# A change to a kernel

A Trainium2 kernel in Tile. Each change is traced through the code before it is run; then its result is given, and at the end why.

## The inputs

From the reference program:

~~~python
D_MODEL = 1024
BATCH = 1
SEQ = 512
DEPTH = 1
D_MIX = D_MODEL
D_LRU = D_MIX // 2
LRU_BLOCKS = 8
LRU_BLOCK = D_LRU // LRU_BLOCKS
CONV_WIDTH = 4
LRU_C = 8.0
N_HEADS = 8
N_KV_HEADS = 2
GQA_GROUP = N_HEADS // N_KV_HEADS
HEAD_DIM = (D_MIX - D_LRU) // N_HEADS
D_ATTN = N_HEADS * HEAD_DIM
WINDOW = 128
BLOCK_Q = 128
D_FF = 2816
RMS_EPS = 1e-6
D_IN = 2 * D_LRU + (N_HEADS + 2 * N_KV_HEADS) * HEAD_DIM
MASK_VALUE = -1e30
kernel_name = "hybrid_rglru_swa_sink_macaron"
_drawn_inputs = setup_inputs
def setup_inputs(seed: int = 0) -> dict:
    key = jax.random.key(seed)
    ks = jax.random.split(key, 32)
    f32 = jnp.float32
    def nrm(k, shape, scale):
        return jax.random.normal(k, shape, f32) * scale
    def gain(k, n):
        return 1.0 + 0.05 * jax.random.normal(k, (DEPTH, n), f32)
    u = jax.random.uniform(ks[13], (DEPTH, D_LRU), f32, 0.9, 0.999)
    return {
        "x": jax.random.normal(ks[0], (BATCH, SEQ, D_MODEL), f32),
        "ffn1_pre_g": gain(ks[1], D_MODEL),
        "ffn1_w_gu": nrm(ks[2], (DEPTH, D_MODEL, 2 * D_FF), D_MODEL ** -0.5),
        "ffn1_w_down": nrm(ks[3], (DEPTH, D_FF, D_MODEL), D_FF ** -0.5),
        "ffn1_post_g": gain(ks[4], D_MODEL),
        "mix_pre_g": gain(ks[5], D_MODEL),
        "w_in": nrm(ks[6], (DEPTH, D_MODEL, D_IN), D_MODEL ** -0.5),
        "conv_w": nrm(ks[7], (DEPTH, CONV_WIDTH, D_LRU), CONV_WIDTH ** -0.5),
        "conv_b": nrm(ks[8], (DEPTH, D_LRU), 0.01),
        "w_rg": nrm(ks[9], (DEPTH, LRU_BLOCKS, LRU_BLOCK, LRU_BLOCK), LRU_BLOCK ** -0.5),
        "b_rg": nrm(ks[10], (DEPTH, D_LRU), 0.01),
        "w_ig": nrm(ks[11], (DEPTH, LRU_BLOCKS, LRU_BLOCK, LRU_BLOCK), LRU_BLOCK ** -0.5),
        "b_ig": nrm(ks[12], (DEPTH, D_LRU), 0.01),
        "lru_lambda": jnp.log(u) - jnp.log1p(-u),
        "sinks": nrm(ks[14], (DEPTH, N_HEADS), 1.0),
        "g_lru_out": gain(ks[15], D_LRU),
        "g_attn_out": gain(ks[16], D_ATTN),
        "w_o": nrm(ks[17], (DEPTH, D_MIX, D_MODEL), D_MIX ** -0.5),
        "mix_post_g": gain(ks[18], D_MODEL),
        "ffn2_pre_g": gain(ks[19], D_MODEL),
        "ffn2_w_gu": nrm(ks[20], (DEPTH, D_MODEL, 2 * D_FF), D_MODEL ** -0.5),
        "ffn2_w_down": nrm(ks[21], (DEPTH, D_FF, D_MODEL), D_FF ** -0.5),
        "ffn2_post_g": gain(ks[22], D_MODEL),
    }
def setup_inputs(seed=0):
    import zlib
    import numpy as np
    out = dict(_drawn_inputs(seed))
    spreads = {}
    factors = {'conv_b': 2.778, 'b_rg': 39.638, 'b_ig': 28.127, 'ffn2_post_g': 3.582}
    for name, (base, spread) in spreads.items():
        noise = np.random.default_rng([zlib.crc32(name.encode()), seed]).standard_normal(out[name].shape)
        drawn = base * np.exp(spread * noise) if base else spread * noise
        out[name] = __import__('jax').numpy.asarray(drawn.astype(out[name].dtype))
    for name, factor in factors.items():
        out[name] = (out[name] * factor).astype(out[name].dtype)
    return out
~~~

## The kernel

This version passes the check below. Parts that the changes do not touch are left out, as marked.

~~~python
from contextlib import ExitStack
import concourse.bass as bass
import concourse.tile as tile
from concourse import mybir
from concourse.masks import make_identity
from concourse._compat import with_exitstack
F32 = mybir.dt.float32
F32R = mybir.dt.float32r
U8 = mybir.dt.uint8
AF = mybir.ActivationFunctionType
ALU = mybir.AluOpType
AX = mybir.AxisListType
P = 128
T = 512
NB = T // P
D = 1024
KD = D // P
F = 2816
FC = F // P
C = 512
KC = C // P
HD = 64
# ... lines 23 to 29 stand in the diff
CLASSIC1, CLASSIC2 = 4, 6
SEVEN_DOWN1, SEVEN_DOWN2 = (4, 16), (6, 18)
PUMPS = [(2, 1)] * 8 + [(1, 1), (1, 0), (4, 0)]
FILLS = {1: 4, 2: 5, 4: 5, 5: 5, 7: 5}
WARM = 6
AHEAD = 4
LATE = 3
ROWS = [
    ("ffn1_post_g", KD), ("mix_pre_g", KD), ("mix_post_g", KD), ("ffn2_pre_g", KD),
    ("conv_w", 4 * KC), ("conv_b", KC), ("b_rg", KC), ("b_ig", KC), ("lru_lambda", KC),
    ("g_lru_out", KC), ("g_attn_out", KC),
]
class Weights:
    def __init__(self):
        self.raws, self.tiles, self.left, self.units = [], {}, [], []
        self.loaded = self.rounded = self.split = self.taken = 0
        self.ready, self.todo, self.owed = {}, [], []
    def raw(self, load):
        self.raws.append(load)
        self.left.append(0)
        return len(self.raws) - 1
    def unit(self, raw, cast, low, pre=None):
        self.units.append((raw, cast, low, pre))
        self.left[raw] += 1
    def load(self, n=1):
        for _ in range(n):
            self.load_one()
    def load_one(self):
        if self.loaded < len(self.raws):
            self.tiles[self.loaded] = self.raws[self.loaded]()
            self.loaded += 1
    def round(self):
        if self.rounded < len(self.units):
            raw, cast, _, pre = self.units[self.rounded]
            if pre:
                pre()
            self.ready[self.rounded] = cast(self.tiles[raw])
            self.rounded += 1
    def fill(self, n, early=False):
        while self.split < min(self.taken + n, len(self.units)):
            if self.rounded == self.split:
                self.round()
            raw, _, low, _ = self.units[self.split]
            low(self.tiles[raw], *self.ready[self.split])
            self.split += 1
            self.left[raw] -= 1
            if not self.left[raw]:
                if self.owed:
                    self.owed.pop(0)()
# ... lines 79 to 82 left out
    def later(self, n, fn, *args):
        self.todo.append((self.taken + n, fn, args))
    def take(self, ahead=AHEAD):
# ... lines 86 to 88 left out
        for i, fn, args in todo:
            if i <= self.taken:
                fn(*args)
            else:
                self.todo.append((i, fn, args))
        return self.ready.pop(self.taken - 1)
@with_exitstack
def tile_layer(ctx: ExitStack, tc: tile.TileContext, out: bass.AP, **ins: bass.AP):
    nc = tc.nc
    pe, dve, act, pool, sync = nc.tensor, nc.vector, nc.scalar, nc.gpsimd, nc.sync
    const = ctx.enter_context(tc.tile_pool(name="const", bufs=1))
    big = ctx.enter_context(tc.tile_pool(name="big", bufs=1))
    wpool = ctx.enter_context(tc.tile_pool(name="wpool", bufs=1))
    tmp = ctx.enter_context(tc.tile_pool(name="tmp", bufs=2))
    small = ctx.enter_context(tc.tile_pool(name="small", bufs=4))
    psum = ctx.enter_context(tc.tile_pool(name="psum", bufs=8, space=bass.MemoryType.PSUM))
    hbm = ctx.enter_context(tc.tile_pool(name="hbm", bufs=1, space=bass.MemoryType.DRAM))
    E = mybir.EngineType
    ctx.enter_context(tc.manual_schedule(engines={E.PE, E.DVE, E.Activation, E.Pool, E.SP}))
    ALL = slice(0, T)
    HALF = [slice(0, T // 2), slice(T // 2, T)]
    HALF_D = [slice(0, T), slice(T, D)]
    def bank(name):
# ... lines 112 to 117 stand in the diff
    w1, w2, w_in, w_o = ins["ffn1_w_gu"], ins["ffn2_w_gu"], ins["w_in"], ins["w_o"]
    def load_raw(srcs, nk, w, name):
        raw = wpool.tile([P, nk * w], F32, tag="raw", name=f"raw_{name}", bufs=NRAW).rearrange("p (k c) -> p k c", k=nk)
        o = 0
        for src in srcs:
            n = src.shape[1]
            sync.dma_start(raw[:, :, o:o + n], src.rearrange("(k p) c -> p k c", p=P))
            o += n
        return raw
    class Deferred:
        def tensor_sub(self, *args):
            self.args = args
        def run(self):
            dve.tensor_sub(*self.args)
    class Shared:
        parts = slice(0, KD // 2), slice(KD // 2, KD)
        def tensor_sub(self, lo, x, hi):
            for eng, ks in zip((dve, pool), self.parts):
                eng.tensor_sub(lo[:, ks], x[:, ks], hi[:, ks])
    deferred, shared = Deferred(), Shared()
    def w_tiles(nk, c, name):
        return (wpool.tile([P, nk, c], F32R, tag="whi", name=f"whi_{name}", bufs=NWS),
                wpool.tile([P, nk, c], F32R, tag="wlo", name=f"wlo_{name}", bufs=NWS))
# ... lines 141 to 155 left out
    def add_cols(src, c, nk, name, r0=0, low=(dve, dve)):
        return add_pair([src[0, r0 * P:(r0 + nk) * P, c * P:(c + 2) * P]], nk, f"{name}{c}_", low)
# ... lines 158 to 163 left out
    def add_quad(w_gu, f, name):
        half = slice(0, D // 2), slice(D // 2, D)
        srcs = [[w_gu[0, ks, o + f * P:o + (f + 2) * P] for o in (0, F)] for ks in half]
        rx, ry = (W.raw(lambda i=i: load_raw(srcs[i], 4, 4 * P, f"{name}{'xy'[i]}{f}_")) for i in range(2))
        gate, up = slice(0, 2 * P), slice(2 * P, 4 * P)
        a, c, b, d = (rx, gate), (rx, up), (ry, gate), (ry, up)
        def of(block):
            return W.tiles[block[0]][:, :, block[1]]
        def unit(block, n, pre=None):
            def cast(raw):
                assert ry < W.loaded
                hi, lo = w_tiles(4, 2 * P, f"{name}{n}{f}_")
# ... lines 176 to 189 left out
    def add_octo(w_gu, f, name):
# ... lines 191 to 193 left out
        rx, ry = ([W.raw(lambda half=half, q=q: load_raw(srcs(half, q), 2, 8 * P, f"{name}{'xy'[half]}{f}{q}_")) for q in range(2)] for half in range(2))
        gate, up = slice(0, T), slice(T, 2 * T)
        def of(block):
            return W.tiles[block[0]][:, :, block[1]]
        def unit(block, n, pre=None):
            def cast(raw):
                hi, lo = w_tiles(2, T, f"{name}{n}{f}_")
# ... lines 201 to 216 left out
    def add_seven_down(wd, f, name):
        rx, ry = (W.raw(lambda i=i: load_raw([wd[0, (f + k) * P:(f + k + 2) * P, HALF_D[i]] for k in (0, 2)], 2, D, f"{name}{'yx'[i]}d{f}_")) for i in (1, 0))
        first, second = HALF_D
        b11, b21, b12, b22 = (ry, first), (ry, second), (rx, first), (rx, second)
        def of(block):
            return W.tiles[block[0]][:, :, block[1]]
        def unit(block, n, pre=None):
            def cast(raw):
                hi, lo = w_tiles(2, T, f"{name}d{n}{f}_")
# ... lines 226 to 235 left out
        unit(b11, "p", combine(dve.tensor_add, b12, b12, b22))
        unit(b12, "q")
        unit(b21, "r", combine(dve.tensor_add, b12, b12, b11))
        unit(b12, "s", combine(dve.tensor_sub, b11, b12, b22))
        unit(b22, "t", combine(dve.tensor_add, b21, b12, b21))
        unit(b21, "u")
        unit(b11, "v")
# ... lines 243 to 261 left out
    for c in (0, 2):
        for add in add_cols(w_in, c, KD, "xl", 0, (dve, shared if c else dve)):
# ... lines 264 to 273 left out
    for c in (0, 2):
        for add in add_cols(w_in, KC + c, KD, "gt"):
# ... lines 276 to 300 left out
    xn = [[t2k(f"xn{b}{hf}") for hf in range(2)] for b in range(NB)]
    rows_t = t2k("rows")
# ... lines 303 to 307 left out
    for i in range(2):
        load_x(0, i)
        for o in (0, F):
            r = first_raw[o, i] = t2k(f"first{o}{i}").rearrange("p (k c) -> p k c", k=4)
# ... lines 312 to 315 left out
    n_rows = sum(n for _, n in ROWS)
# ... lines 317 to 341 left out
    half_g = const.tile([P, KD], F32, name="half_g")
    nsink = const.tile([P, 8], F32, name="nsink")
    def colrange(name):
        lo, n = col_of[name]
# ... lines 346 to 348 left out
    def make_cols():
# ... lines 350 to 352 left out
        dve.tensor_scalar(half_g, colrange("ffn1_post_g"), 0.5, None, op0=ALU.mult)
        dve.tensor_scalar(nsink, sinks, -1.0, None, op0=ALU.mult)
    def mm3(ps, w, k, x, start, stop):
        (hi, lo), (xh, xl) = w, x
        pe.matmul(ps, hi[:, k, :], xh, start=start, stop=False)
        pe.matmul(ps, hi[:, k, :], xl, start=False, stop=False)
        pe.matmul(ps, lo[:, k, :], xh, start=False, stop=stop)
# ... lines 360 to 367 left out
    def k_high(ws, banks, xs, sl, ks):
        for k in ks:
            xh = xs[k][0][:, sl]
            for (hi, lo), ps in zip(ws, banks):
                pe.matmul(ps[:, sl], hi[:, k, :], xh, start=k == 0, stop=False)
                pe.matmul(ps[:, sl], lo[:, k, :], xh, start=False, stop=False)
    def k_low(ws, banks, xs, sl):
        n = len(xs)
        for (hi, lo), ps in zip(ws, banks):
# ... lines 377 to 404 left out
    def stream():
        xs = [wpool.tile([P, 4 * T], F32, tag="raw", name=f"xT{i}", bufs=NRAW) for i in range(2)]
# ... lines 407 to 409 left out
    def x_parts(name):
        return [(t2k(f"xh_{name}{c}", F32R), t2k(f"xl_{name}{c}", F32R)) for c in range(KD)]
# ... lines 412 to 415 left out
    class Next:
        def __init__(self, name, pre=None, gain=None, dealt=False):
# ... lines 418 to 421 left out
            self.acc = tmp.tile([P, T], F32, tag="acc", name=f"acc_n{name}", bufs=3)
            self.rms = [InvRms([self.acc], mean_d, h, f"n{name}{h}") for h in range(2)]
            self.R = None
        def high(self, c, h):
            x_high(self.xs[c], xT[c][:, HALF[h]], col(self.pre, c), HALF[h])
        def low(self, c, h):
            x_low(self.xs[c], xT[c][:, HALF[h]], col(self.pre, c), HALF[h])
        def sum_squares(self, h):
            sl = HALF[h]
            for c in range(KD):
                if c == 0:
                    act.activation(self.acc[:, sl], xT[c][:, sl], AF.Square)
                else:
                    sq = square(xT[c][:, sl], sl, f"n{self.name}{c}{h}")
                    (dve if h else pool).tensor_add(self.acc[:, sl], self.acc[:, sl], sq)
        def stats(self):
            for h in range(2):
                self.rms[h].stats()
        def spread(self):
            if self.R is None:
                self.R = big.tile([P, T], F32, tag="R", name=f"R_{self.name}")
                for h in range(2):
                    act.copy(self.R[:, HALF[h]], self.rms[h].spread())
        def sums(self, k):
            n = f"{self.name}{k}"
            xa, xb, t13, t24 = (wt(f"{s}_{n}") for s in ("xa", "xb", "ta", "tb"))
            b11 = t2k(f"b11_{n}", F32R)
            highs = [t2k(f"{s}h_{n}", F32R) for s in ("b2", "t13", "t24")]
            l, r = HALF
            dealt = (lambda t: t.rearrange("p (t b) -> p b t", b=NB)) if self.dealt else lambda t: t
            for x, c in ((xa, k), (xb, k + 4)):
                dve.scalar_tensor_tensor(x.rearrange("p (b t) -> p b t", b=NB) if self.dealt else x, dealt(xT[c]), self.gain(c), dealt(self.R), op0=ALU.mult, op1=ALU.mult)
            act.copy(b11[:, l], xa[:, l])
            dve.tensor_sub(t13[:, l], xa[:, r], xa[:, l])
            dve.tensor_sub(t13[:, r], xb[:, r], xa[:, r])
            dve.tensor_sub(t24[:, l], xb[:, r], t13[:, l])
            dve.tensor_sub(t24[:, r], xb[:, l], t24[:, l])
            for h, x in zip(highs, (xb, t13, t24)):
                act.copy(h, x)
            self.made = n, xa, b11, highs, (xb, t13, t24)
        def lows(self, k):
            n, xa, b11, highs, xs = self.made
            l, r = HALF
            dve.tensor_sub(b11[:, r], xa[:, l], b11.bitcast(F32)[:, l])
            self.t["b11", k] = b11[:, l], b11[:, r]
            for s, h, x, names in zip(("b2", "t13", "t24"), highs, xs, (("b21", "b22"), ("t1", "t3"), ("t2", "t4"))):
                lo = t2k(f"{s}l_{n}", F32R)
                dve.tensor_sub(lo, x, h.bitcast(F32))
                for i, m in enumerate(names):
                    self.t[m, k] = h[:, HALF[i]], lo[:, HALF[i]]
    class Residual:
        def __init__(self, name, gain):
            self.name, self.gain, self.two = name, gain, False
            self.ys = [None] * KD
            self.acc, self.acc2 = (tmp.tile([P, T], F32, tag="acc", name=f"acc{i}_{name}", bufs=3) for i in "ab")
            self.rms = [InvRms([self.acc2], mean_d, h, f"{name}{h}") for h in range(2)]
        def chunk(self, c, ps, part=None, eng=pool, first=None):
            if part is not None:
                (dve.tensor_sub if c >= KD // 2 else dve.tensor_add)(part, ps, part)
            else:
                part = t2k(f"y_{self.name}{c}")
                dve.tensor_copy(part, ps)
            self.ys[c] = part
            self.two = self.two or eng is not pool
            acc = self.acc if eng is pool else self.acc2
            if (c == 0) if first is None else first:
                act.activation(acc, part, AF.Square)
            else:
                eng.tensor_add(acc, acc, square(part, ALL, f"{self.name}{c}"))
        def late(self, c, ps, part, h):
            sl = HALF[h]
            if part is not None:
                self.ys[c] = part
                (dve.tensor_sub if c >= KD // 2 else dve.tensor_add)(part[:, sl], ps[:, sl], part[:, sl])
            else:
                if self.ys[c] is None:
                    self.ys[c] = t2k(f"y_{self.name}{c}")
                dve.tensor_copy(self.ys[c][:, sl], ps[:, sl])
        def late_square(self, c, h):
            self.sq = square(self.ys[c][:, HALF[h]], HALF[h], f"{self.name}{c}{h}")
        def late_add(self, h, first):
            sl = HALF[h]
            if first and not self.two:
                dve.tensor_add(self.acc2[:, sl], self.acc[:, sl], self.sq)
                return
            if first:
                dve.tensor_add(self.acc2[:, sl], self.acc2[:, sl], self.acc[:, sl])
            dve.tensor_add(self.acc2[:, sl], self.acc2[:, sl], self.sq)
        def scale(self, c, h, bc):
            y = self.ys[c][:, HALF[h]]
            dve.scalar_tensor_tensor(y, y, self.gain(c), bc, op0=ALU.mult, op1=ALU.mult)
        def add(self, c, h):
            sl = HALF[h]
            (pool if c % 2 else dve).tensor_add(xT[c][:, sl], self.ys[c][:, sl], xT[c][:, sl])
    def boundary(res, late, xs, parts, nxt, name):
        for i, (c, w) in enumerate(late):
            b = product(w, xs, HALF[0], f"{name}y{c}0")
            res.late(c, b, parts and parts[c], 0)
            res.late_square(c, 0)
            res.late_add(0, i == 0)
            W.fill((2, 3, 3)[i])
        def steps(ks, h, bc):
            for k in ks:
                res.scale(k, h, bc)
            for k in ks:
                res.add(k, h)
# ... lines 528 to 530 left out
        def spread(h):
            bcs[h] = res.rms[h].spread()
# ... lines 533 to 536 left out
        hooks = [{}, {n // 2: res.rms[0].stats, n // 2 + 1: lambda: W.fill(4)}, {0: spread_a}]
        for i, (c, w) in enumerate(late):
            b = product(w, xs, HALF[1], f"{name}y{c}1", hooks[i])
            if i == LATE - 1:
                for k in (2, 3):
                    res.scale(k, 0, bcs[0])
                res.add(2, 0)
                res.add(3, 0)
                res.late_add(1, False)
            res.late(c, b, parts and parts[c], 1)
            if i == LATE - 1:
                nxt.high(2, 0)
            res.late_square(c, 1)
            if i == 0:
                res.late_add(1, True)
        res.scale(4, 0, bcs[0])
        res.late_add(1, False)
        nxt.high(3, 0)
        res.scale(5, 0, bcs[0])
        for k in (4, 5):
            res.add(k, 0)
        for k in (4, 5):
            nxt.high(k, 0)
        ws = [W.take(0) for _ in range(4)]
        banks = [bank(f"{name}n{i}") for i in range(4)]
        k_high(ws, banks, nxt.xs, HALF[0], range(0, 4))
        for k in (6, 7):
            res.scale(k, 0, bcs[0])
        for k in (6, 7):
            res.add(k, 0)
        res.rms[1].stats()
# ... lines 568 to 585 left out
    class Hidden:
# ... lines 587 to 595 left out
        def both(self, f, eng):
            eng.tensor_mul(self.u[f], self.u[f], self.g.pop(f))
        def split(self, f):
            us, n = self.u.pop(f), f"{self.name}{f}"
            hh, hl = t2k(f"hh{n}", F32R), t2k(f"hl{n}", F32R)
# ... lines 601 to 603 left out
        def high(self, name, x):
            hh = t2k(f"hh{name}", F32R)
            act.copy(hh, x)
            self.forms[name] = hh, x
        def low(self, name):
            hh, x = self.forms[name]
            hl = t2k(f"hl{name}", F32R)
# ... lines 611 to 637 left out
        def quad(self, f, last, ahead, seven_down=False, beside=lambda i: None):
            n = f"{self.name}{f}"
            l, r = HALF
            hs = None if seven_down else [(t2k(f"hh{n}{j}", F32R), t2k(f"hl{n}{j}", F32R)) for j in range(2)]
            def seven(b, form, first, ahead=AHEAD):
                hi, lo = W.take(ahead)
                for j in range(2):
                    o, js = b[:, HALF[j]], slice(j * P, (j + 1) * P)
                    for k in range(4):
                        xh, xl = self.nxt.t[form, k]
                        for i, (w, x) in enumerate(((hi, xh), (hi, xl), (lo, xh))):
                            pe.matmul(o, w[:, k, js], x, start=first and i + j + k == 0, stop=k == 3 and i == 2, skip_group_check=True)
            def low_parts(x, h):
# ... lines 651 to 653 left out
                def own(t):
                    return t.rearrange("p (t b) -> p b t", b=NB)[:, 2 * h:2 * h + 2] if self.nxt.dealt else t[:, HALF[h]]
# ... lines 656 to 662 left out
            def last_half():
                dve.tensor_mul(g1, g1, u4)
            A, D, B = (bank(f"{s}{n}") for s in "adb")
            p1, p7, u4 = (wt(f"{s}{n}") for s in ("p1", "p7", "u4"))
            u2, g1 = ((t2k if seven_down else wt)(f"{s}{n}") for s in ("u2", "g1"))
            seven(A, "b11", True)
# ... lines 669 to 673 left out
            act.copy(u2, A)
# ... lines 675 to 683 left out
            dve.tensor_add(u2, u2, D)
            dve.tensor_mul(u2, p1, u2)
            W.later(1, low_parts, u2, 0)
            beside(5)
            seven(A, "b22", False, ahead)
            act.activation(g1, A, AF.Silu)
            if last:
                last_half()
                low_parts(g1, 1)
            else:
                W.later(1, last_half)
                W.later(2, low_parts, g1, 1)
# ... lines 696 to 698 left out
        def octo(self, f, beside):
# ... lines 700 to 703 left out
            h_hbm = hbm.tile([4 * P, T], F32, name=f"h_{n}")
            def seven(b, form, first, i):
                for q in range(2):
                    hi, lo = W.take()
                    for tb in range(2):
                        blk = slice(tb * P, (tb + 1) * P)
                        for k in range(2):
                            xh, xl = self.nxt.t[form, 2 * q + k]
                            for j, (x, w) in enumerate(((xh, hi), (xl, hi), (xh, lo))):
                                pe.matmul(b[tb], x[:, blk], w[:, k, :], start=first and q + k + j == 0, stop=q + k == 2 and j == 2, skip_group_check=True)
                    did(i + q / 2)
            def each(fn, *args):
                for xs in zip(*args):
                    fn(*xs)
            def turned(xs, h):
                for tb, x in enumerate(xs):
                    dve.transpose(z.rearrange("p (j n b) -> p b j n", n=32, b=NB)[:, 2 * h + tb], x.rearrange("p (j n) -> p j n", n=32))
                def put():
                    for i in range(4):
                        sync.dma_start(h_hbm[:, i * P:(i + 1) * P].rearrange("(j a) n -> a j n", a=32), z[32 * i:32 * (i + 1)].rearrange("p (j n) -> p j n", n=P))
                if h:
# ... lines 725 to 734 stand in the diff
            seven(A, "b11", True, 0)
            each(act.copy, B, A)
            seven(Dd, "t3", True, 1)
            each(act.copy, p7, Dd)
            seven(A, "t2", False, 2)
            each(act.copy, u2, A)
            seven(B, "b21", False, 3)
            W.later(1, each, silu, p1, B)
            seven(A, "t1", False, 4)
            each(act.copy, u4, A)
            W.later(1, each, add, u4, p7)
            seven(Dd, "t4", False, 5)
            each(add, u2, Dd)
            each(mul, u2, p1)
            W.later(1, turned, u2, 0)
            seven(A, "b22", False, 6)
            each(silu, g1, A)
            W.later(1, each, mul, g1, u4)
            W.later(1, turned, g1, 1)
            return h_hbm
# ... lines 755 to 763 stand in the diff
                self.seven_left(f, x[0, 0], 0)
            return {2: [fetch], 3.5: [begin], 4.5: [lambda: self.seven_right(f, x[0, 1], 0)], 5: [lambda: self.seven_left(f, x[1, 0], 1)],
                    5.5: [lambda: self.seven_right(f, x[1, 1], 1)], 6: [lambda: self.steps.pop(0)()]}
        def fetched(self, f, h_hbm):
            for c in range(f, f + 4):
                x = t2k(f"hx{self.name}{c}")
                sync.dma_start(x, h_hbm[(c - f) * P:(c - f + 1) * P])
                self.u[c] = x
        def classic(self, n, banks, extra, ahead=AHEAD):
            xs, nxt = self.nxt.xs, self.nxt
            extra = dict(extra)
            def beside(i):
                for fn, k in extra.get(i, ()):
                    fn(k)
            for f in range(2, n):
                pg = product(W.take(ahead), xs, name=f"pg{self.name}{f}", hooks={4: nxt.stats} if f == 2 and nxt.R is None else {})
                if f == 2:
                    nxt.spread()
                    for i in range(2):
                        self.gate(i, banks[2 * i])
                        self.up(i, banks[2 * i + 1])
# ... lines 785 to 800 left out
            return [self.hs.pop(f) for f in range(n)]
        def chunks(self, f0, f1, ahead=AHEAD):
            for f in range(f0, f1, 2):
                self.quad(f, f == f1 - 2, ahead if f == f1 - 2 else AHEAD)
            return [self.hs.pop(f) for f in range(f0, f1)]
        def last_chunks(self, f, h_hbm, extra):
            self.fetched(f, h_hbm)
            todo = list(range(f, f + 4))
            self.quad(f + 4, True, AHEAD, beside=lambda i: (extra.get(i, lambda: None)(), self.split(todo.pop(0)) if i > 1 else None))
            return [self.hs.pop(c) for c in range(f, f + 6)]
# ... lines 811 to 815 left out
    def seven_down(hid, f, one, part, forms=None):
        forms = forms or hid.seven_forms(f)
        A, B, Dd, E_ = ([bank(f"y{s}{hid.name}{f}{i}") for i in range(2)] for s in "abde")
        for banks, form, blocks in ((A, "a11", []), (Dd, "s3", [(1, 1)]), (B, "a12", [(0, 0)]), (A, "s2", [(1, 0)]),
# ... lines 820 to 824 left out
            if hid.steps:
                hid.steps.pop(0)()
            for i in range(2 if form != "a11" else 0):
                st = t2k("stage")
# ... lines 829 to 832 left out
    n1 = Next("a", gain=lambda c: g1[:, c:c + 1], dealt=True)
    ssx = const.tile([P, 2 * NB], F32, name="ssx")
    g1 = const.tile([P, KD], F32, name="g1")
# ... lines 836 to 849 left out
    def turned_high(h, c, tp, eng=act):
        for j in range(2):
            x, g = n1.xs[c + j], g1[:, c + j:c + j + 1]
# ... lines 853 to 856 left out
    def turned_low(h, c, tp):
        for j in range(2):
            x_low(n1.xs[c + j], tp[:, HALF[j]], g1[:, c + j:c + j + 1], HALF[h])
# ... lines 860 to 864 left out
        (hi, lo), sl = ws[j], slice(4 * i, 4 * i + 4)
        return hi[:, sl, :], lo[:, sl, :], first_raw[(0, F)[j], i]
    def first_hi(j, i):
        hi, lo, raw = piece(j, i)
        act.copy(hi, raw)
    def first_lo(j, i, eng=dve):
        hi, lo, raw = piece(j, i)
# ... lines 872 to 890 left out
    dve.tensor_copy(g1, g1_ps[:, :KD])
# ... lines 892 to 924 left out
    ws += [W.take(0) for _ in range(2)]
# ... lines 926 to 930 left out
    for b in range(NB):
# ... lines 932 to 947 left out
    n1.sums(0)
# ... lines 949 to 951 left out
    n1.sums(1)
    n1.lows(1)
    make_cols()
    def decay_factor():
        lam = colrange("lru_lambda")
        def s4(name):
            return const.tile([P, KC], F32, name=name)
# ... lines 959 to 969 left out
        q = s4("q")
        dve.tensor_scalar(q, s2, 1.0 / 15, None, op0=ALU.mult)
        for n in (13, 11, 9, 7, 5, 3):
            dve.scalar_tensor_tensor(q, q, 1.0 / n, s2, op0=ALU.add, op1=ALU.mult)
        dve.scalar_tensor_tensor(q, q, 1.0, s, op0=ALU.add, op1=ALU.mult)
        ka = s4("ka")
        dve.tensor_scalar(ka, lam, 0.0, LRU_C, op0=ALU.min, op1=ALU.mult)
        dve.scalar_tensor_tensor(ka, q, -2.0 * LRU_C, ka, op0=ALU.mult, op1=ALU.add)
        nka = s4("nka")
        dve.tensor_scalar(nka, ka, -1.0, None, op0=ALU.mult)
        return ka, nka
    gw, home = {}, []
    v4 = lambda t: t.rearrange("p (a b) -> p a b", a=NB)
    up8 = t2k("up8", U8).rearrange("p (a b) -> p a b", a=NB)
    up8f = up8.rearrange("p a b -> p (a b)")
    def load_gates():
        for nm in ("w_rg", "w_ig"):
            t = t2k(f"bd_{nm}").rearrange("p (a b) -> p a b", a=KC)
            pool.memset(t, 0.0)
            src = ins[nm][0].rearrange("(c j) i o -> j i c o", j=2)
            for j in range(2):
                sync.dma_start(t[j * HD:(j + 1) * HD, :, j * HD:(j + 1) * HD], src[j])
            gw[nm] = t
    def split_gates():
        for nm, w in gw.items():
            hi, lo = (t2k(f"{p}_{nm}", F32R).rearrange("p (a b) -> p a b", a=KC) for p in ("hi", "lo"))
            act.copy(hi, w)
# ... lines 997 to 1003 stand in the diff
        pool.affine_select(v4(upf), v4(neg), pattern=[[0, NB], [1, P]], base=0, channel_multiplier=-1, compare_op=ALU.is_gt, fill=0.0)
        pool.memset(neg, MASK_VALUE)
        dve.tensor_copy(up8f, upf)
        return neg
    hid = Hidden("a", n1)
    res = Residual("r1", lambda c: half_g[:, c:c + 1])
    in_hbm = [hbm.tile([P, 2, 2, T // 2], F32, name=f"yp_a{i}") for i in range(KD // 2)]
    def in_halves(t):
        return t.rearrange("p (a b) -> p a b", a=2)
    def by_channels(banks, w, h, first):
        (hi, lo), (hh, hl_) = w, h
        for m in range(4):
            o, ms = banks[m // 2][:, HALF[m % 2]], slice(m * P, (m + 1) * P)
            for k in range(2):
                js = HALF[k]
                for i, (a, x) in enumerate(((hi, hh), (hi, hl_), (lo, hh))):
                    pe.matmul(o, a[:, k, ms], x[:, js], start=first and i + k + m % 2 == 0, stop=k == 1 and i == 2, skip_group_check=True)
    def lend(tiles):
        for x, h in zip(tiles, xT_hbm):
            pool.dma_start(h, x)
    def give_back():
        tiles, xT[:] = stream()
        for x, h in zip(tiles, xT_hbm):
            pool.dma_start(x, h)
        return tiles
    parts = [None] * KD
    late, h_hbm, decay = [], {}, []
    for g, (f0, f1) in enumerate(GROUPS1):
        if g:
            h_hbm[f0] = hid.octo(f0, hid.seven_forms_of(before, h_hbm[before]) if g > 1 else {2: [lambda: decay.append(decay_factor())]})
            if g > 1:
                seven_down(hid, before, by_channels, lambda half, dh, i: in_hbm[2 * dh + i][:, half], hid.forms)
            if f1 == FC:
                W.owed = [lambda: None] * 2
            before = f0
            if f1 < FC:
                continue
            xs = hid.last_chunks(f0, h_hbm[f0], {})
            ka, nka = decay[0]
        else:
            xs = hid.classic(f1, banks, {})
        if f1 == FC:
            for c in range(5):
                parts[c] = t2k(f"yp_a{c}")
                sync.dma_start(in_halves(parts[c]), in_hbm[c // 2][:, :, c % 2])
        for c in range(KD):
            if f1 == FC and c == 0:
                load_gates()
            if f1 == FC and c == 0:
                neg = masks()
            if f1 == FC and c == 1:
                for i in range(5, KD):
                    parts[i] = t2k(f"yp_a{i}")
                    sync.dma_start(in_halves(parts[i]), in_hbm[i // 2][:, :, i % 2])
            if f1 == FC and c == 1:
                preload(AF.Sqrt)
                x_tiles[:] = give_back()
            if f1 == FC and c == 3:
                split_gates()
            if f1 == FC and c >= KD - LATE:
                late.append((c, W.take(0)))
                W.fill(3)
                continue
            if c == 0:
                two = [W.take(), W.take()]
                pair_banks = [bank(f"ya{g}{i}") for i in range(2)]
                for k, x in enumerate(xs):
# ... lines 1071 to 1073 left out
            if g == 0 and c in (0, 1, 3, 4):
                (n1.sums if c in (0, 3) else n1.lows)(2 + c // 3)
            if g == 0:
                st = t2k("stage")
# ... lines 1078 to 1082 left out
            else:
                res.chunk(c, b, parts[c])
    mx = Next("mx", "mix_pre_g")
    xl_banks = boundary(res, late, xs, parts, mx, "a")
# ... lines 1087 to 1097 left out
    def conv(c0, xps):
        for j in range(2):
            ci = c0 + j
            xcs.append(t2k(f"xc{ci}"))
            act.activation(xcs[ci], xps[ci][:, 4:], AF.Identity, bias=col("conv_b", ci), scale=col("conv_w", 3 * KC + ci))
        for w in range(3):
            for j in range(2):
                ci = c0 + j
                dve.scalar_tensor_tensor(xcs[ci], xps[ci][:, 1 + w:1 + w + T], col("conv_w", w * KC + ci), xcs[ci], op0=ALU.mult, op1=ALU.add)
    def lru_gates(ci):
        pr, pi = bank(f"rg{ci}"), bank(f"ig{ci}")
        for ps, nm in ((pr, "w_rg"), (pi, "w_ig")):
            mm3(ps, gw[nm], ci, xc_parts[ci], True, True)
        r = t2k(f"r{ci}")
        act.activation(r, pr, AF.Sigmoid, bias=col("b_rg", ci))
        ig = wt(f"ig{ci}")
        act.activation(ig, pi, AF.Sigmoid, bias=col("b_ig", ci))
        u = xcs[ci]
        pool.tensor_mul(u, ig, u)
        t = t2k(f"th{ci}")
        act.activation(t, r, AF.Tanh, scale=nka[:, ci:ci + 1])
        rs_.append(r)
        us_.append(u)
        th.append(t)
    xc_parts = {}
    def split_xc(ci):
        xh, xl = wt(f"xch{ci}", T, F32R), wt(f"xcl{ci}", T, F32R)
        act.copy(xh, xcs[ci])
        pool.tensor_sub(xl, xcs[ci], xh.bitcast(F32))
        xc_parts[ci] = xh, xl
    pk = in_product("pk", {4: mx.stats}, 2)
    W.fill(3)
    mx.spread()
    R = mx.R
    xps = [conv_in(ci, b) for ci, b in enumerate(xl_banks)]
    k0, q0 = home[0][:, :P], home[0][:, T:2 * T]
    def in_parts(b, first, name, low=dve):
        x = scaled(wt(name), b)
        dve.tensor_copy(first, x[:, :P])
        xh, xl = t2k(f"{name}h", F32R), t2k(f"{name}l", F32R)
        act.copy(xh, x)
        low.tensor_sub(xl, x, xh.bitcast(F32))
        return xh, xl
    conv(0, xps)
    split_xc(0)
    kT = in_parts(pk, k0, "kT", pool)
    pv = in_product("pv")
    vT = scaled(wt("vT"), pv)
    conv(2, xps)
    qT = []
    for j in range(4):
        b = in_product(f"pq{j}")
        if j < KC - 1:
            split_xc(j + 1)
        lru_gates(j)
        qT.append(in_parts(b, q0[:, j * P:(j + 1) * P], f"qT{j}", deferred if j == 3 else dve))
        if j == 0:
            vt = bank("vt")
            for b in range(NB):
                pe.transpose(vt[:, b * P:(b + 1) * P], vT[:, b * P:(b + 1) * P], ident)
            v = t2k("v")
            dve.tensor_copy(v, vt)
    preload(AF.Exp)
    GC, GA = 0.7978845608028654, 0.044715
    Gs = {}
    todo = []
    def later(i, fn, *args):
        todo.append((i, fn, args))
    def run_due(i):
        nonlocal todo
        due, todo = [t for t in todo if t[0] <= i], [t for t in todo if t[0] > i]
        for _, fn, args in due:
            fn(*args)
    gts, gqs = {}, {}
    def gelu_a(ci, b):
        gts[ci] = scaled(wt(f"gt{ci}"), b)
        gqs[ci] = square(gts[ci], ALL, f"g{ci}", (GC * GA) ** 0.5)
    def gelu_b(ci):
        dve.scalar_tensor_tensor(gqs[ci], gqs[ci], GC, gts[ci], op0=ALU.add, op1=ALU.mult)
    def gelu_c(ci):
        act.activation(gqs[ci], gqs[ci], AF.Tanh)
    def gelu_d(ci):
        G = t2k(f"G{ci}")
        dve.scalar_tensor_tensor(G, gqs[ci], 1.0, gts[ci], op0=ALU.add, op1=ALU.mult)
        Gs[ci] = G
    def fill_steps():
        for ci in range(KC):
# ... lines 1185 to 1190 left out
            if ci < KC - 1:
# ... lines 1192 to 1198 left out
    def pump(n):
        for _ in range(n):
# ... lines 1201 to 1217 left out
    ssq = const.tile([P, NB], F32, name="ssq")
# ... lines 1219 to 1239 left out
    def scores(b, n):
# ... lines 1241 to 1256 left out
        nm = small.tile([P, 4], F32, tag="nm", name=f"nm{b}{n}")
        dve.scalar_tensor_tensor(nm, mx_, -scale, nsink[:, 4 * n:4 * n + 4], op0=ALU.mult, op1=ALU.min)
        es = small.tile([P, 4], F32, tag="es", name=f"es{b}{n}")
        dve.tensor_add(es, nm, sinks[:, 4 * n:4 * n + 4])
        unit[b, n] = heads, nm, es
    def exps(b, n):
        heads, nm, es = unit[b, n]
        dsum = small.tile([P, 4], F32, tag="dsum", name=f"dsum{b}{n}")
        sc = wt(f"sc{b}{n}")
        for j in range(4):
            hs = slice(j * P, (j + 1) * P)
            act.activation(sc[:, hs], heads[j], AF.Exp, bias=nm[:, j:j + 1], scale=scale, accum_out=dsum[:, j:j + 1])
# ... lines 1269 to 1273 left out
    def turn_p(b, n):
# ... lines 1275 to 1282 left out
        if b > 0:
            pp = wt(f"pp{b}{n}")
            pool.affine_select(v4(pp), v4(pa), pattern=[[0, NB], [-1, P]], base=0, channel_multiplier=1, compare_op=ALU.is_gt, fill=0.0)
        pool.affine_select(v4(pa), v4(pa), pattern=[[0, NB], [1, P]], base=0, channel_multiplier=-1, compare_op=ALU.is_ge, fill=0.0)
        unit[b, n] = pa, pp
    def values(b, n):
# ... lines 1289 to 1302 left out
        yn = t2k(f"yn{b}")
        h8 = lambda t: t.rearrange("p (h d) -> p h d", h=8)
        dve.tensor_mul(h8(yn), h8(po), rden.unsqueeze(2).to_broadcast([P, 8, HD]))
        yns.append(yn)
        sum_of = lambda: act.activation(wt(f"junk{b}"), yn, AF.Square, accum_out=ssq[:, b:b + 1])
        if b < NB - 1:
# ... lines 1309 to 1311 left out
    rat = const.tile([P, NB], F32, name="rat")
    def root_rms(bs):
        act.activation(rat[:, bs], ssq[:, bs], AF.Sqrt, bias=eps, scale=1.0 / C)
    def invert_rms(bs):
        dve.reciprocal(rat[:, bs], rat[:, bs])
        for b in range(NB)[bs]:
# ... lines 1318 to 1321 left out
    units = [(b, n) for b in range(NB) for n in range(2)]
    for ci in range(KC):
# ... lines 1324 to 1326 left out
    for now in range(n_units + 2):
# ... lines 1328 to 1343 left out
        if now == 5:
            for ci in range(KC):
                root(ci)
            preload(AF.Exp)
        if now == 6:
            for ci in range(KC):
                root_u(ci)
            for ci in (2, 3):
                scan(ci)
        if now == n_units:
            scan(0)
            deferred.run()
            preload(AF.Sqrt)
            root_rms(slice(0, NB - 1))
    root_rms(slice(NB - 1, NB))
    invert_rms(slice(0, NB - 1))
    invert_rms(slice(NB - 1, NB))
    pump(100)
    ysp = [None] * KD
    scan(1)
    run_due(n_units + 1)
    gelu_b(KC - 2)
    gts[KC - 1] = scaled(wt(f"gt{KC - 1}"), gts[KC - 1])
    tps = [bank(f"atp{ci}") for ci in range(KC)]
    for ci, tp in enumerate(tps):
        for b in range(NB):
            pe.transpose(tp[:, b * P:(b + 1) * P], yns[b][:, ci * P:(ci + 1) * P], ident)
        ysp[ci + KC] = t2k(f"yah{ci}", F32R), t2k(f"yal{ci}", F32R)
        x_high(ysp[ci + KC], tp, col("g_attn_out", ci), ALL)
        if ci == 2:
            gqs[KC - 1] = square(gts[KC - 1], ALL, f"g{KC - 1}", (GC * GA) ** 0.5)
            for i in (0, 1):
                x_low(ysp[i + KC], tps[i], col("g_attn_out", i), ALL)
            gelu_b(KC - 1)
            preload(AF.Exp)
    for ci in (2, 3):
        gelu_c(ci)
    for ci in (2, 3):
        x_low(ysp[ci + KC], tps[ci], col("g_attn_out", ci), ALL)
    accl = tmp.tile([P, T], F32, tag="acc", name="acc_lru", bufs=3)
    def add_square(ci):
        if ci == 0:
            act.activation(accl, hl[0], AF.Square)
        else:
            dve.tensor_add(accl, accl, square(hl[ci], ALL, f"l{ci}"))
    def gated(ci):
        dve.scalar_tensor_tensor(hl[ci], gqs[ci], 1.0, hl[ci], op0=ALU.add, op1=ALU.mult)
    for ci in (0, 2, 1, 3):
        pool.tensor_mul(hl[ci], hl[ci], Gs[ci] if ci in Gs else gts[ci])
    for ci in (2, 3):
        gated(ci)
    for ci in range(KC):
# ... lines 1396 to 1398 left out
    res = Residual("r2", lambda c: col("mix_post_g", c))
    EARLY = KD - LATE
    def wo_attn(cs):
        ks = range(KC, KD)
        for k in ks:
            for c in cs:
                for part in ws[c]:
                    pe.matmul(banks[c], part[:, k, :], ysp[k][0], start=k == KC and part is ws[c][0], stop=False)
        for c in cs:
            for k in ks:
                pe.matmul(banks[c], ws[c][0][:, k, :], ysp[k][1], start=False, stop=False)
    ws, banks = [], []
    for c in range(EARLY):
        ws.append(W.take(0))
        banks.append(bank(f"wo{c}"))
# ... lines 1414 to 1420 left out
        if c == EARLY - 2:
            bcs = [l.spread() for l in lrms]
            for ci in range(KC):
                for h in range(2):
                    dve.tensor_mul(hl[ci][:, HALF[h]], hl[ci][:, HALF[h]], bcs[h])
                y = t2k(f"ylh{ci}", F32R), t2k(f"yll{ci}", F32R)
                x_high(y, hl[ci], col("g_lru_out", ci), ALL)
                x_low(y, hl[ci], col("g_lru_out", ci), ALL)
                ysp[ci] = y
    for k in (0, 1):
        for c in range(EARLY):
            mm3(banks[c], ws[c], k, ysp[k], False, False)
    for c in range(EARLY):
        for k in (2, 3):
            mm3(banks[c], ws[c], k, ysp[k], False, k == 3)
        res.chunk(c, banks[c], None, pool if c < 3 else dve, c in (0, 3))
# ... lines 1437 to 1440 left out
    banks = boundary(res, late, ysp, None, n2, "m")
    hid = Hidden("b", n2)
    def mm3_out(ps, h, tb, w, k, cs, start, stop):
        (hh, hl_), (hi, lo) = h, w
# ... lines 1445 to 1449 left out
    def turn_back(c):
        z = t2k(f"z{c}")
# ... lines 1452 to 1455 left out
    parts = {(tb, dh): hbm.tile([P, T], F32, name=f"yp_b{tb}{dh}") for tb in range(NB) for dh in range(2)}
    def by_tokens(banks, w, h, first):
        (hi, lo), (hh, hl_) = w, h
# ... lines 1459 to 1464 left out
    for g, (f0, f1) in enumerate(GROUPS2[:-1]):
# ... lines 1466 to 1471 left out
        hs = hid.classic(f1, banks, {2.5: turns[:2], 3: turns[2:4], 3.5: [(n2.sums, 0)], 4: [(n2.lows, 0)] + turns[4:6], 4.5: [(n2.sums, 1)], 5: [(n2.lows, 1)] + turns[6:]}, AHEAD - 1)
        for dh in range(2):
            ybanks = [bank(f"yb{g}{dh}{tb}") for tb in range(NB)]
            for f in range(f0, f1):
                if f % 2 == 0:
                    w = W.take()
                for tb in range(NB):
                    mm3_out(ybanks[tb], hs[f - f0], tb, w, f % 2, ALL, f == f0, f == f1 - 1)
                if g == 0 and (dh, f) in ((0, 0), (0, 2), (1, 2), (1, 4)):
                    (n2.sums if f == 2 * dh else n2.lows)(2 + dh)
            for tb in range(NB):
                st = t2k("stage")
# ... lines 1484 to 1487 left out
    for tb in range(NB):
        for dh in range(2):
            parts[tb, dh] = t2k(f"yp_b{tb}{dh}")
# ... lines 1491 to 1493 left out
    for i in range(2):
        x = wpool.tile([P, 2 * D], F32, tag="raw", name=f"x_rows{i}", bufs=NRAW)
        for j in range(2):
            x_rows.append(x[:, j * D:(j + 1) * D])
            pool.dma_start(x_rows[-1], x_hbm[(2 * i + j) * P:(2 * i + j + 1) * P])
    preload(AF.Sqrt)
    grow = [t2k(f"grow{dh}") for dh in range(2)]
# ... lines 1501 to 1510 left out
    for tb in range(NB):
        end = tb == NB - 1
# ... lines 1513 to 1520 left out
        for i, f in steps:
            dh, c0, c1 = pieces[i]
            mm3_out(banks[i][:, :c1 - c0], hs[f - f0], tb, weights(f, dh), f % 2, slice(c0, c1), f == f0, f == f1 - 1)
            if f == f1 - 1:
# ... lines 1525 to 1529 left out
                if end:
                    last.append(wt(f"last{i}")[:, :c1 - c0])
# ... lines 1532 to 1567 left out
~~~

## The check

Each version is built for the chip and then run in the instruction-level simulator with its race detector on. The run must end, and the outputs must be finite and agree with the reference within bounds. A version can fail by a data race, a semaphore race, a deadlock, NaN or inf, wrong values, a read of memory that it has not written, or a refusal by the build. The simulator fills memory that was never written with NaN and refuses most reads of bytes that still belong to an earlier tile. Tile gives a tile its slot at its first write; tiles of one tag take their slots in the order in which the code first writes them, while other ready work may be reordered; a deadlock over slots is found when the kernel is built.

## Change 1, to the kernel above

~~~diff
--- before.py
+++ after.py
@@ -23,7 +23,7 @@
 EPS = 1e-6
 LRU_C = 8.0
 MASK_VALUE = -1e30
-NT2K = 42
+NT2K = 38
 NW = 8
 NWS = 6
 NRAW = 5
@@ -112,6 +112,8 @@
         return psum.tile([P, T], F32, tag="bank", name=name)
     def t2k(name, dt=F32):
         return big.tile([P, T], dt, tag="t2k", name=name, bufs=NT2K)
+    def wide(name):
+        return big.tile([P, NB * T], F32, tag="z", name=name, bufs=2)
     def wt(name, w=T, dt=F32):
         return tmp.tile([P, w], dt, tag="w", name=name, bufs=NW)
     W = Weights()
@@ -725,10 +727,10 @@
                     W.later(1, put)
             def pair(make, name):
                 return [make(f"{name}{n}{tb}") for tb in range(2)]
-            z = big.tile([P, NB * T], F32, tag="z", name=f"z{n}", bufs=1)
+            z = wide(f"z{n}")
             A, Dd, B = (pair(bank, s) for s in "adb")
             p1, p7, u4 = (pair(wt, s) for s in ("p1", "p7", "u4"))
-            u2, g1 = (pair(t2k, s) for s in ("u2", "g1"))
+            u2, g1 = pair(lambda nm: tmp.tile([P, T], F32, tag="acc", name=nm, bufs=3), "u2"), pair(t2k, "g1")
             silu = lambda o, x: act.activation(o, x, AF.Silu)
             add = lambda o, x: dve.tensor_add(o, o, x)
             mul = lambda o, x: dve.tensor_mul(o, o, x)
@@ -755,9 +757,10 @@
         def seven_forms_of(self, f, h_hbm):
             x = {}
             def fetch():
+                z = wide(f"hx{self.name}{f}")
                 for s in range(2):
                     for h in range(2):
-                        x[s, h] = t2k(f"hx{self.name}{f}{s}{h}")
+                        x[s, h] = z[:, (2 * s + h) * T:(2 * s + h + 1) * T]
                         sync.dma_start(x[s, h].rearrange("p (j n) -> p j n", j=2), h_hbm[2 * s * P:2 * (s + 1) * P, HALF[h]].rearrange("(j p) n -> p j n", p=P))
             def begin():
                 self.forms, self.blocks = {}, {}
@@ -997,7 +1000,7 @@
             pool.tensor_sub(lo, w, hi.bitcast(F32))
             gw[nm] = hi, lo
     def masks():
-        home.append(big.tile([P, NB * T], F32, tag="z", name="home", bufs=1))
+        home.append(wide("home"))
         neg = home[0][:, 2 * T:3 * T]
         upf = wt("upf")
         pool.memset(neg, 1.0)
~~~

### Trace

1. The diff, hunk by hunk.
 - `NT2K = 42` becomes 38. Tag `t2k` in pool `big` loses four slots of 512 × 4 = 2048 bytes per partition.
 - `wide(name)` is new: tag `z`, `[P, NB * T]` F32, 8192 bytes, `bufs=2`.
 - In `octo`, `z` comes from `wide`, so its tag has two slots instead of one. The `u2` pair moves from `t2k` to tag `acc` (pool `tmp`, `bufs=3`); `g1` stays in `t2k`.
 - In `fetch`, four `t2k` tiles become four 512-column slices of one `wide` tile.
 - In `masks`, `home` comes from `wide`.

2. Space. `t2k` gives back 4 × 2048 = 8192 bytes and the second `z` slot takes 8192. `acc` keeps three slots. The total does not move.

3. Are the new operands legal? `u2` is still `[P, T]` F32 in SBUF: `act.copy` writes it, VectorE adds and multiplies in place, `dve.transpose` reads it. The `fetch` slices, 2s+h = 0..3, cover columns 0..2047 of 2048. Each is `[P, 512]`, so the `"p (j n) -> p j n"` view with j=2 and n=256 still matches `HALF[h]`. Bounds and writers agree; each slice is filled by its own DMA.

4. Can the `z` ring block? The first `octo` writes its z from `turned(u2, 0)` and `put` reads it out. The next `octo` calls `fetch` at key 2, after five takes; the `W.later(1, ...)` chain for `turned(g1, 1)` and `put` has run by then. The fetch takes the second slot, and that `octo`'s own z takes the first once the earlier `put` has read it. A middle trip repeats this: between them, the next fetch and that `octo`'s own z need the prior `octo`'s z and the prior fetched tile to be finished with, and the prior `put` and `seven_down` stand earlier in the code. `home` is first written after the last `octo`. No cycle shows in the printed lines. The bodies of `seven_left` and `seven_right` are left out.

5. Can the `acc` ring block? `n1` and `r1` call `tmp.tile` early, but slots are given at first write. `res.chunk` writes `r1`'s tiles only in the last group, after the last `octo`. Each `octo` holds two of three slots from `each(act.copy, u2, A)` to `turned(u2, 0)`, seven takes later. Before the second FFN, `n2.acc` has been read by `nxt.stats`, and `r2`'s tiles belong to a boundary already passed. This ring closes.

6. The smaller `t2k` tag also serves phases that have neither `u2` nor the fetched tiles. Does any such phase need more than 38 at once? The question is tested in the mixer loop `for j in range(4)`, at its last trip. Tiles written by then and still to be read:
 - `mx.xs`: `x_parts` makes `xh` and `xl` for each of KD = 8, so 16. The `gt` columns are still to be multiplied with them: `gelu_a(ci, b)` takes those products, and it and `fill_steps` are defined after this loop.
 - `up8`: written in `masks`, `t2k("up8", U8)`, the mask for the scores: 1.
 - `xc0..3`: kept as `us_` through `u = xcs[ci]` for the scans: 4.
 - `kTh`, `kTl`: 2; and `v`, written at j == 0: 1.
 - `qT0..2`, high and low: 6.
 - `r0..3`, appended to `rs_`: 4.
 - `th0..3`, appended to `th`, with `root(ci)` at `now == 5`: 4.
 The sum is 16 + 1 + 4 + 2 + 1 + 6 + 4 + 4 = 38.

7. The next line is `qT.append(in_parts(b, q0[...], "qT3", deferred ...))`. Inside it, `xh, xl = t2k("qT3h"), t2k("qT3l")` and then `act.copy(xh, x)`. The high part is the 39th tile, and the low part, written by the deferred subtraction, is the 40th. With 42 slots both fit; with 38 not even the first does.

8. Are any of the 38 finished with earlier than counted? The gate pairs `hi_`/`lo_` for `w_rg` and `w_ig` are four more tiles, last read by `lru_gates(3)`; they are already excluded. `xch`, `xcl`, `kT`'s x, `vT` and `ig` come from `wt`, tag `w`, and are not counted. `xps` carries T + 4 columns and cannot be a `t2k`. The residual's `ys` are not counted either, so the sum is a lower estimate. `r` was read by `Tanh` in `lru_gates`, yet it is stored in `rs_`; its later reader is in left-out lines. If every `r` were dead the count would be 36, but the list exists only for a later use, and the recurrence needs the decay from `r` after `preload(AF.Exp)`, which follows the loop.

9. Could something later free a slot for `qT3h`? The engines are all under `tc.manual_schedule`, so ACT issues in code order; the Trainium skill's PSUM page states the ScalarE queue is strict FIFO. Every later ACT step (`exps`, the decay exponentials, the square roots) stands behind the blocked copy. `mx.xs` needs the `gt` products, whose PSUM banks and consumers belong to the code after the loop. `kT` and `qT0..2` are freed only after scores, `v` after the values from `exps`, and `th`, `r`, `u` after the roots and scans. The scores of both head groups from block 1 on also need `qT3` itself. The 39th tile thus waits on releases that wait behind it.

10. Weighing. The `z` and `acc` rings close on the printed lines, and slice bounds and space do too. The cut to 38 was measured against the FFN phases, where six tiles left the tag; the mixer gained nothing and holds about 40. Such a wait over slots is found at build, before any value could go wrong. The remaining doubt is the unseen readers of `r` and of `mx.xs`. The forecast is a slot deadlock on `t2k` at `qT3h`.

Verdict before the run: it deadlocks (chance of passing: 12 in 100).

### Result

The version deadlocked.

~~~text
DeadlockException: Deadlock detected!
Tile qT3h_4370 (needed by I-4372, InstTensorCopy from kernel.py::1141) is waiting for a slot of tag 't2k' of pool 'big' (bufs=38); all of that tag's slots are held by kTh_4093, kTl_4094, qT0h_4198, qT0l_4199, qT1h_4262, qT1l_4263, qT2h_4317, qT2l_4318, r0_4188, r1_4252, r2_4307, r3_4360, th0_4193, th1_4257, th2_4312, th3_4365, up8_588, v_4207, xc0_4076, xc1_4078, xc2_4137, xc3_4139, xh_mx0_3507, xh_mx1_3509, xh_mx2_3511, xh_mx3_3513, xh_mx4_3515, xh_mx5_3517, xh_mx6_3519, xh_mx7_3521, xl_mx0_3508, xl_mx1_3510, xl_mx2_3512, xl_mx3_3514, xl_mx4_3516, xl_mx5_3518, xl_mx6_3520, xl_mx7_3522.
Tile raw_wo6__4821 (needed by I-4822, InstDMACopy from kernel.py::126) is waiting for a slot of tag 'raw' of pool 'wpool' (bufs=5); all of that tag's slots are held by raw_wo0__4210, raw_wo2__4322, raw_wo4__4490, xT0_3401, xT1_3402.
If the tiles on a line above must be live at the same time, raise bufs= for their tag or give some of them another tag.
  line 1567, in kernel: with _tile.TileContext(nc) as tc:
~~~

## Trying a fix

Steps 6 and 7 found this: `qT3h` waits for tag `t2k` with `bufs=38`, and the 38 named holders are the counted ones, `r0` to `r3` included. The second line, `raw_wo6_` on `raw` with `bufs=5`, likely follows from it. The repair moves the high parts of `qT` into the idle second `z` slot.

~~~diff
--- before.py
+++ after.py
@@ -113,6 +113,6 @@
     def t2k(name, dt=F32):
         return big.tile([P, T], dt, tag="t2k", name=name, bufs=NT2K)
-    def wide(name):
-        return big.tile([P, NB * T], F32, tag="z", name=name, bufs=2)
+    def wide(name, dt=F32):
+        return big.tile([P, NB * T], dt, tag="z", name=name, bufs=2)
     def wt(name, w=T, dt=F32):
         return tmp.tile([P, w], dt, tag="w", name=name, bufs=NW)
@@ -1135,8 +1135,9 @@
     xps = [conv_in(ci, b) for ci, b in enumerate(xl_banks)]
     k0, q0 = home[0][:, :P], home[0][:, T:2 * T]
-    def in_parts(b, first, name, low=dve):
+    def in_parts(b, first, name, low=dve, high=None):
         x = scaled(wt(name), b)
         dve.tensor_copy(first, x[:, :P])
-        xh, xl = t2k(f"{name}h", F32R), t2k(f"{name}l", F32R)
+        xh = t2k(f"{name}h", F32R) if high is None else high
+        xl = t2k(f"{name}l", F32R)
         act.copy(xh, x)
         low.tensor_sub(xl, x, xh.bitcast(F32))
@@ -1149,4 +1150,5 @@
     conv(2, xps)
     qT = []
+    q_high = wide("qTh", F32R)
     for j in range(4):
         b = in_product(f"pq{j}")
@@ -1154,5 +1156,5 @@
             split_xc(j + 1)
         lru_gates(j)
-        qT.append(in_parts(b, q0[:, j * P:(j + 1) * P], f"qT{j}", deferred if j == 3 else dve))
+        qT.append(in_parts(b, q0[:, j * P:(j + 1) * P], f"qT{j}", deferred if j == 3 else dve, q_high[:, j * T:(j + 1) * T]))
         if j == 0:
             vt = bank("vt")
~~~

After the last `octo` only `home` holds a `z` slot, so `q_high` fits without new space. With all four `qT` pairs made, `t2k` holds 36 of 38, the same two spare slots as 40 of 42 before. The high parts are read by the same scores and end close together. The main risk is a later phase that the first deadlock hid: `classic` of the second FFN holds `n2.xs`, two sets of sums and hidden chunks at once, possibly above 38. Chance of passing: 57 in 100.

The patched version passed the check.

The pass confirms that the second `z` slot can hold the four `qT` high parts and that the `raw` wait went with the first; it was not run on a chip. The patch cures the fault and keeps every hunk of the change. It gives up separate release: the four high parts leave their slot together. That their reads end close together rests on the left-out bodies of `scores` and `products`. The second FFN, named as the main risk, fits in 38.

## Why change 1 failed

The rule comes from the kind of wait reported: a write that needs a slot cannot proceed when every holder of the tag is released only by work ordered behind that write. `manual_schedule` fixes that order here. Before the change, `NT2K = 42` protected these lines, with two slots to spare over the 40 tiles live once `qT3` was made.

On a chip. The build stops while the instructions are being ordered, so no program exists and nothing reaches a chip.

The trace in hindsight. The forecast was right, by the true cause. Steps 6 and 7 decided it, and the run of the patched version agrees.

Step 8's "If every `r` were dead the count would be 36" holds only with both `qT3` halves included, 40 less four; of the 38 that the step asks about, 34 would be left. Its "lower estimate" was exact: no `ys` tile is among the holders.

Step 5 is false in placing the read of `n2.acc` by `nxt.stats` before the second FFN: `classic` passes `nxt.stats` as a hook of its `f == 2` product, inside that FFN. The printed lines call `octo` only in the `GROUPS1` loop, so the step's conclusion on the ring does not rest on it.

The result settles the doubt over `r` and `mx.xs`: all four `r` and all 16 `mx` parts are among the holders. Steps 8 and 9 rested there on left-out readers. Step 4 rested on the left-out bodies of `seven_left` and `seven_right`; the patched version builds with two `z` slots and three `acc` slots, which agrees with the conclusions of steps 4 and 5 that neither ring blocks.

To carry over. When a shared tag's `bufs` is cut because one phase gave tiles up, count the live tiles in every other phase using that tag, up to the first write that needs one more, and check whether any holder is released by work that is not ordered behind that write.
